# A change to a kernel

A Trainium2 kernel in raw Bass. Each change is traced through the code before it is run; then its result is given, and at the end why.

## The inputs

From the reference program:

~~~python
D_MODEL = 1024
BATCH = 1
SEQ = 256
DEPTH = 2
HEAD_DIM = 64
GROUP_HEADS = 4
GROUP_WIDTH = GROUP_HEADS * HEAD_DIM
N_GROUPS = 4
D_MIX = N_GROUPS * GROUP_WIDTH
NSA_HEADS = GROUP_HEADS
GDN_HEADS = GROUP_HEADS
MLSTM_HEADS = GROUP_HEADS
CMP_STRIDE = 16
CMP_BLOCK = 2 * CMP_STRIDE
CMP_HIDDEN = 256
SLC_BLOCK = 64
N_SLC = 16
N_LOCAL_SLC = 2
WINDOW = 512
Q_BLOCK = 128
FORCE = 1e6
N_BUCKETS = 32
MAX_DISTANCE = 128
SC_WIDTH = 3
GDN_CONV = 4
GDN_CHUNK = 64
MLSTM_CHUNK = 64
D_FF = 2816
N_SUBLAYERS = 3
EPS = 1e-6
D_IN = sum(s for _, s in IN_LAYOUT)
N_META = 16
N_EVEN = (DEPTH + 1) // 2
N_ODD = DEPTH // 2
LRU_WIDTH = D_MODEL // 2
LRU_HEADS = 4
LRU_HEAD_DIM = LRU_WIDTH // LRU_HEADS
CONV_WIDTH = 4
LRU_C = 8.0
MLA_HEADS = 8
MLA_NOPE = 64
MLA_ROPE = 32
MLA_V = 64
MLA_Q_RANK = D_MODEL // 4
MLA_KV_RANK = D_MODEL // 8
ATTN_BLOCK = 128
EVEN_IN = 2 * LRU_WIDTH + MLA_Q_RANK + MLA_KV_RANK + MLA_ROPE
EVEN_MIX = LRU_WIDTH + MLA_HEADS * MLA_V
RET_HEADS = 4
def setup_inputs(seed=0):
    out = dict(first_inputs(seed))
    for name, value in second_inputs(seed + 1).items():
        if name != "x":
            out[name + "_2"] = value
    return out
def setup_inputs(seed=0):
    import zlib
    import numpy as np
    out = dict(_drawn_inputs(seed))
    spreads = {}
    factors = {'norm_g': 3.759,
     'b_in': 3.134,
     'q_norm_g': 8.0,
     'k_norm_g': 8.0,
     'cmp_pos': 2.871,
     'gdn_A_log': 3.621,
     'gdn_norm_g': 8.0,
     'mlstm_norm_g': 8.0,
     'mix_norm_g': 7.314,
     'ev_conv_b_2': 3.943,
     'ev_b_rg_a_2': 47.018,
     'ev_b_rg_x_2': 26.474,
     'ev_q_norm_g_2': 8.0,
     'ev_kv_norm_g_2': 8.0}
    for name, (base, spread) in spreads.items():
        noise = np.random.default_rng([zlib.crc32(name.encode()), seed]).standard_normal(out[name].shape)
        drawn = base * np.exp(spread * noise) if base else spread * noise
        out[name] = jnp.asarray(drawn.astype(out[name].dtype))
    for name, factor in factors.items():
        out[name] = (out[name] * factor).astype(out[name].dtype)
    return out
~~~

## The kernel

This version passes the check below. Parts that the changes do not touch are left out, as marked.

~~~python
from collections import defaultdict
from contextlib import ExitStack
import numpy as np
import concourse.bass as bass
from concourse import mybir
F32 = mybir.dt.float32
ACT = mybir.ActivationFunctionType
ALU = mybir.AluOpType
AX = mybir.AxisListType
MUL, ADD, SUB, MAX, MIN = ALU.mult, ALU.add, ALU.subtract, ALU.max, ALU.min
P = 128
D = 1024
KD = D // P
T = 256
NMETA = 16
TA = T + NMETA
NL = 2
DH = 64
NH = 4
DFF = 2816
# ... lines 21 to 26 stand in the diff
NCMP = 15
ARENA = 31400
IN_SIZES = [("a_q", 256), ("a_k_cmp", 64), ("a_v_cmp", 64), ("a_k_slc", 64), ("a_v_slc", 64), ("a_k_win", 64),
# ... lines 30 to 37 left out
FEATURE_COLS = np.concatenate([IN_AT[n] for n in (
# ... lines 39 to 41 left out
TOKEN_COLS = np.concatenate([IN_AT[n] for n in (
# ... lines 43 to 46 left out
ADA_CHUNKS = 24 * KD // CB
UP_CHUNKS = 2 * FT * KD // CB
DOWN_CHUNKS = FT * KD // CB
# ... lines 50 to 56 stand in the diff
    at, o = {}, 0
    for n, w in widths:
        at[n] = (o, o + w)
# ... lines 60 to 66 left out
CONSTS, NC1 = columns([
    ("ident", P), ("ones", P), ("pair_ones", P), ("dup_lo", P), ("dup_hi", P), ("cum", P), ("half0", P),
    ("half1", P), ("future", P), ("cmp_valid", 2 * 16), ("buckets", 512), ("c", KD), ("eps", 1), ("eps_dh", 1),
# ... lines 70 to 113 left out
def blocks_t(w, cols=None):
    if cols is not None:
        w = w[:, cols]
    k, n = w.shape
    return w.reshape(k // P, P, n // P, P).transpose(2, 0, 1, 3).reshape(-1, P, P)
def blocks_m(w, width=4):
    k, n = w.shape
    g = n // (width * P)
    return w.reshape(k // P, P, g, width, P).transpose(2, 0, 3, 1, 4).reshape(-1, P, P)
def to_chunks(blocks):
    n = blocks.shape[0] // CB
    return blocks.reshape(n, CB, P, P).transpose(0, 2, 1, 3).reshape(n, P, CB * P)
def pair_up(w13):
    k, n = w13.shape
    return w13.reshape(k, 2, FT, P).transpose(0, 2, 1, 3).reshape(k, n)
def layout_layer(i, l):
    tok = np.zeros((D, 4 * P), np.float32)
# ... lines 131 to 146 stand in the diff
        lo, hi = LAYER_PARAMS[name]
        out[:a.shape[0], lo:hi] = a.reshape(a.shape[0], -1)
    twice = lambda a: np.concatenate([a, a], 0)
# ... lines 150 to 158 left out
    put("cmp_k_w2", np.concatenate([w2, w2], 2))
# ... lines 160 to 179 left out
NDECAY = 256 + 256 + 128
# ... lines 181 to 249 left out
class Ring:
# ... lines 251 to 253 left out
    def block(self, n=1):
        if self.blk == 0:
            self.pe.wait_ge(self.landed[self.pos], 16)
            self.pe.sem_clear(self.landed[self.pos])
# ... lines 258 to 260 left out
    def after(self, mm, signal=None):
# ... lines 262 to 268 left out
        if self.blk == CB:
            self.spent.append(self.pos)
            self.blk, self.pos = 0, (self.pos + 1) % R
    def flush(self):
        while self.spent:
            self.pe.drain().then_inc(self.free[self.spent.pop(0)], 1)
    def skip(self, n):
        self.pos = (self.pos + n) % R
class Steps:
    def __init__(self, names):
        self.names, self.n = names, 0
    def __call__(self, ins, name=None):
        self.n += 1
        if name is not None:
            assert name not in self.names, name
            self.names[name] = self.n
        return ins
    def mark(self, name):
# ... lines 287 to 295 stand in the diff
        def sem(name):
            return ctx.enter_context(nc.semaphore(name))
        ring = sb("ring", [P, R, CB * P])
# ... lines 299 to 303 left out
        csil = sb("csil", [P, KD])
        small = sb("small", [P, 1200])
        arena = sb("arena", [P, ARENA])
        bank = [ctx.enter_context(nc.psum_tensor(f"bank{b}", [P, 512], F32)) for b in range(8)]
        def K(name, lo=0, hi=None):
            a, b = CONSTS[name]
            return cst[:, a + lo:(b if hi is None else a + hi)]
# ... lines 311 to 326 left out
        A = Carve(arena, 0, ARENA)
# ... lines 328 to 334 left out
        Z = Carve(arena, z0, z0 + 6272)
        Nm, NTm, Xm, XTm = Z(8, P), Z(8, P), Z(8, P), Z(8, P)
        sT = Z(16, P)
        Z = Carve(arena, z0, z0 + 6272)
        hid = Z(FT, T)
        sil = Z(2, T)
        Z = Carve(arena, z0, z0 + 6272)
        Ot = Z(2, 2, 4, 65)
        Z = Carve(arena, z0, z0 + 6272)
        table_rows = Z(NH, 512)
        A.o = z0 + 6272
        prA = A(10, T)
        gates = prA[:, 0:4, :]
        cpad = A(6, 260)
        upad = A(2, 258)
# ... lines 350 to 356 stand in the diff
        TE = A(16, P)
# ... lines 358 to 363 stand in the diff
        gk, gv = A(2, T), A(2, T)
        O = Carve(arena, o0, o0 + 1024)(2, 8, DH)
        mk = A(2, T)
        vb, kbe = A(2, T), A(2, T)
# ... lines 368 to 373 stand in the diff
        C = Carve(small, 0, 1200)
        gs = C(2, NH, 3)
# ... lines 376 to 416 left out
        decay = M2(NH, NDECAY)
        ret, gr = M2(16, N2), M2(16, N2)
        sqr = Carve(arena, M2.o, ARENA)
# ... lines 420 to 430 left out
            return tb2[:, a + lo:(b if hi is None else a + hi)]
        ALL, REAL = slice(0, TA), slice(NMETA, TA)
# ... lines 433 to 438 stand in the diff
        silu_done = [sem(f"silu_done{b}") for b in range(2)]
        hid_done = sem("hidden_done")
        tensor_done, vector_done, scalar_done = sem("tensor_done"), sem("vector_done"), sem("scalar_done")
        consts_in, x_in, params_in, table_in = sem("consts_in"), sem("x_in"), sem("params_in"), sem("table_in")
        spill, back, out_done = sem("bias_spilled"), sem("bias_back"), sem("out_done")
        layer_done = sem("layer_done")
        meta_in, decay_in = sem("meta_in"), sem("decay_in")
        go = {e: sem(f"next_layer_{e}") for e in ("tensor", "vector", "scalar")}
        block = ctx.enter_context(nc.Block())
        def next_layer(eng, who):
            eng.drain().then_inc(layer_done, 1)
            eng.wait_ge(go[who], 1)
            eng.sem_clear(go[who])
        @block.sync
        def _(sp):
            sp.dma_start(cst[:, :], consts_d).then_inc(consts_in, 16)
            sp.dma_start(table33[0:33, :], table_d).then_inc(table_in, 16)
            sp.dma_start(xT[:, :, NMETA:TA], xT_d).then_inc(x_in, 16)
            sp.dma_start(xT[:, :, 0:NMETA], meta_d).then_inc(meta_in, 16)
            def load(s, index, stream=wstream):
                sp.wait_ge(free[s], 1)
                sp.sem_clear(free[s])
                sp.dma_start(ring[:, s, :], stream[index]).then_inc(landed[s], 16)
            with sp.Fori(0, NL) as l:
                with sp.Fori(0, LAYER_TURNS - 1) as turn:
                    for s in range(R):
                        load(s, l * LAYER_SLOTS + turn * R + s)
                for s in range(LAYER_CHUNKS - (LAYER_TURNS - 1) * R):
                    load(s, l * LAYER_SLOTS + (LAYER_TURNS - 1) * R + s)
            with sp.Fori(0, TURNS2) as turn:
                for s in range(R):
                    load(s, turn * R + s, wstream2)
            for s in range(CHUNKS2 - TURNS2 * R):
                load(s, TURNS2 * R + s, wstream2)
        @block.gpsimd
        def _(pool):
            for l in range(NL + 1):
                pool.wait_ge(layer_done, 3)
                for s in (layer_done, tensor_done, vector_done, scalar_done, params_in):
# ... lines 478 to 483 stand in the diff
            W = Ring(pe, ring, landed, free)
            for s in range(R):
                pe.sem_inc(free[s], 1)
            for b in range(2):
                pe.sem_inc(acc_free[b], 1)
            def claim(b):
                pe.wait_ge(acc_free[b], 1)
                pe.sem_clear(acc_free[b])
            def dense(out, rhs, kn, signal=None):
                for k in range(kn):
                    mm = pe.matmul(out, W.block(), rhs(k), start=k == 0, stop=k == kn - 1,
# ... lines 495 to 512 stand in the diff
                    pe.wait_ge(scalar_done, at[f"s_h{s}_{k}"])
                with pe.Fori(0, 2) as turn:
                    for j in range(FT // 2):
                        b = j % 2
                        claim(b)
                        dense(bank[b][:, 0:T], lambda k: hT[:, k, NMETA:TA], KD)
                        dense(bank[b][:, T:2 * T], lambda k: hT[:, k, NMETA:TA], KD, acc_act[b])
                    W.flush()
                pe.wait_ge(hid_done, 2)
                pe.sem_clear(hid_done)
                for m in range(KD):
# ... lines 524 to 530 stand in the diff
                return slice(64 * (h % 2), 64 * (h % 2) + 64)
            def project():
                for k in range(KD):
                    pe.wait_ge(scalar_done, at[f"s_h1_{k}"])
                for m in range(NFT):
# ... lines 536 to 541 stand in the diff
                    w = W.block(4)
                    for tt in range(2):
                        mm = pe.matmul(bank[tt][:, 0:NTC], hT[:, k, NMETA + tt * P:NMETA + (tt + 1) * P],
                                       w[:, 0:NTC], start=k == 0, stop=k == KD - 1)
                        if tt == 1:
                            W.after(mm, acc_dve[1] if k == KD - 1 else None)
# ... lines 548 to 553 stand in the diff
                for j in range(32):
                    w = W.block(2)
                    for u in range(2):
# ... lines 557 to 561 left out
                    W.after(mm)
                t(pe.drain().then_inc(tensor_done, 1), "t_hidc")
                W.flush()
# ... lines 565 to 646 left out
            def mix_norm(which, src0, b):
                pe.wait_ge(scalar_done, at[f"s_sqm{which}"])
                pe.matmul(bank[b][:, 0:T], K("ones"), sq[:, src0, :], start=True, stop=False)
                t(pe.matmul(bank[b][:, 0:T], K("ones"), sq[:, src0 + 1, :], start=False, stop=True).then_inc(tensor_done, 1),
                  f"t_ssm{which}")
            def recurrent():
# ... lines 653 to 738 left out
                for lv in range(1, NLEVEL):
# ... lines 740 to 750 left out
                    for n in range(2):
                        pe.wait_ge(vector_done, at[f"v_pm{lv}_{n}"])
# ... lines 753 to 755 left out
                        for side in range(lv == NLEVEL - 1, 2):
# ... lines 757 to 763 left out
                            t(mm.then_inc(tensor_done, 1), f"t_y{lv}_{n}_{side}")
# ... lines 765 to 783 left out
                for c in range(4):
# ... lines 785 to 811 left out
                    if hf == 1:
                        for hp in range(2):
# ... lines 814 to 819 left out
                            t(mm.then_inc(tensor_done, 1), f"t_in{tt}_{hp}")
# ... lines 821 to 833 left out
            def out_proj():
                pe.wait_ge(vector_done, at["v_y"])
                for m in range(KD):
                    b = m % 2
                    claim(b)
                    dense(bank[b][:, 0:T], lambda k: yT[:, k, :], KD, acc_dve[b])
                W.flush()
# ... lines 841 to 844 left out
                               start=True, stop=True)
            t(mm.then_inc(tensor_done, 1), "t_table")
            next_layer(pe, "tensor")
# ... lines 848 to 864 stand in the diff
                W.skip(LAYER_SLOTS - LAYER_CHUNKS)
                next_layer(pe, "tensor")
            t.n = 0
            x_of = lambda tok_: (lambda k: xT[:, k, tok_])
            def layer_norm(i):
# ... lines 870 to 872 left out
                for k in range(KD):
                    mm = pe.matmul(bank[7][:, 0:n], K("ones"), xT[:, k, tok_], start=k == 0, stop=k == KD - 1)
                t(mm.then_inc(tensor_done, 1), f"t_mean{i}")
                pe.wait_ge(scalar_done, at[f"s_xsq{i}"])
                for k in range(KD):
                    mm = pe.matmul(bank[7][:, 0:n], K("ones"), xsq2[:, k, 0:n], start=k == 0, stop=k == KD - 1)
                t(mm.then_inc(tensor_done, 1), f"t_var{i}")
                for k in range(KD):
                    pe.wait_ge(scalar_done, at[f"s_x{i}_{k}"])
            def mlp(i):
# ... lines 883 to 894 left out
                pe.sem_clear(hid_done)
# ... lines 896 to 900 left out
            def even_mixer():
# ... lines 902 to 909 left out
                t(pe.matmul(bank[3][:, 0:TA], K("ones"), xsq2[:, 2, :], start=True, stop=True).then_inc(tensor_done, 1), "t_ssp")
                pe.wait_ge(vector_done, at["v_xc"])
                for n in range(8):
# ... lines 913 to 919 left out
                    t(pe.drain().then_inc(tensor_done, 1), f"t_rg{n}")
# ... lines 921 to 933 left out
                t(pe.drain().then_inc(tensor_done, 1), "t_v2")
# ... lines 935 to 989 left out
            def odd_mixer():
# ... lines 991 to 997 left out
                for g in range(4):
# ... lines 999 to 1007 left out
                    t(pe.drain().then_inc(tensor_done, 1), f"t_vr{g}")
# ... lines 1009 to 1030 left out
                for h in range(NH):
                    pe.wait_ge(vector_done, at[f"v_sr{h}"])
                    for m in range(4):
                        b = 2 + m
                        if h:
                            pe.wait_ge(scalar_done, at[f"s_ret{h - 1}_{m}"])
# ... lines 1037 to 1044 left out
                        t(pe.matmul(o, vr[0:16, 0, vc_], sr[0:16, h, 0:N2], start=False, stop=True,
                                    skip_group_check=True).then_inc(tensor_done, 1), f"t_ret{h}_{m}")
# ... lines 1047 to 1067 left out
        def _(act):
            s = Steps(names)
            half_ = lambda h: slice(64 * (h % 2), 64 * (h % 2) + 64)
            def take(b):
                act.wait_ge(acc_act[b], 1)
                act.sem_clear(acc_act[b])
            def inv_sqrt(dst, src, scale, eps, name_ln=None, name=None):
                s(act.activation(dst, src, ACT.Ln, bias=eps, scale=scale).then_inc(scalar_done, 1), name_ln)
                act.wait_ge(scalar_done, s.n)
                s(act.activation(dst, dst, ACT.Exp, scale=-0.5).then_inc(scalar_done, 1), name)
            def adaln(i, prev):
                for hf in range(2):
                    if prev is not None:
                        act.wait_ge(vector_done, at[f"v_x{prev}_{hf}"])
# ... lines 1082 to 1088 stand in the diff
                    s(act.activation(h, h, ACT.Identity, bias=mod[:, i, k:k + 1]).then_inc(scalar_done, 1), f"s_h{i}_{k}")
            def ffn():
                with act.Fori(0, 2):
                    for j in range(FT // 2):
                        b = j % 2
                        take(b)
                        act.activation(sil[:, b, :], bank[b][:, 0:T], ACT.Silu).then_inc(silu_done[b], 1)
            def project():
                for m in range(NFT):
                    b = m % 2
                    take(b)
                    dst = prA[:, m, :] if m < 10 else cpad[:, m - 10, 3:3 + T] if m < 16 else prB[:, m - 16, :]
                    act.activation(dst, bank[b][:, 0:T], ACT.Identity, bias=LP("bias_f", m, m + 1))\
                        .then_inc(acc_free[b], 1)
                    if m in (3, 9, 15, 23):
                        s(act.drain().then_inc(scalar_done, 1), f"s_pr{m}")
            def nsa():
                s(act.activation(sq[:, 0:3, :], prA[:, 0:3, :], ACT.Square).then_inc(scalar_done, 1), "s_sq_nsa")
                act.wait_ge(tensor_done, at["t_ss_nsa"])
                s(act.activation(rstd[:, 0:2, :], bank[2][:, :], ACT.Ln, bias=K("eps_dh")).then_inc(scalar_done, 1))
                s(act.activation(rstd[:, 2, :], bank[3][:, 0:T], ACT.Ln, bias=K("eps"), scale=1.0 / DH).then_inc(scalar_done, 1), "s_ln_nsa")
                act.wait_ge(scalar_done, s.n)
                s(act.activation(rstd[:, 0:3, :], rstd[:, 0:3, :], ACT.Exp, scale=-0.5).then_inc(scalar_done, 1), "s_rs_nsa")
# ... lines 1112 to 1148 left out
            def recurrent():
# ... lines 1150 to 1162 left out
                s(act.activation(rstd[:, 0:2, :], bank[2][:, :], ACT.Ln, bias=K("eps_dh"), scale=float(DH)).then_inc(scalar_done, 1))
                s(act.activation(rstd[:, 2:4, :], bank[3][:, :], ACT.Ln, bias=K("eps")).then_inc(scalar_done, 1))
                act.wait_ge(scalar_done, s.n)
                s(act.activation(rstd, rstd, ACT.Exp, scale=-0.5).then_inc(scalar_done, 1), "s_rs_gdn")
# ... lines 1167 to 1197 left out
                for n in range(2):
                    s(act.activation(rstd[:, 2 * n:2 * n + 2, :], bank[2 + n][:, :], ACT.Ln, bias=K("eps"),
                                     scale=1.0 / DH).then_inc(scalar_done, 1))
                act.wait_ge(scalar_done, s.n)
                s(act.activation(rstd, rstd, ACT.Exp, scale=-0.5).then_inc(scalar_done, 1), "s_rs_o")
            act.wait_ge(consts_in, 16)
            act.activation(csil[:, :], K("c"), ACT.Silu)
# ... lines 1205 to 1207 left out
            act.drain()
            act.dma_start(scratch.rearrange("h p n -> p h n"), table_rows).then_inc(spill, 16)
            act.wait_ge(spill, 16)
            act.dma_start(bias, bass.AP(scratch.tensor, 128, [[511, P], [P * 512, NH], [1, 400]]))\
                .then_inc(back, 16)
            act.wait_ge(back, 16)
            act.wait_ge(x_in, 16)
            next_layer(act, "scalar")
            with act.Fori(0, NL) as l:
                s.n = 0
                act.dma_start(lp[:, :], params[l]).then_inc(params_in, 16)
                act.wait_ge(params_in, 16)
                adaln(0, None)
                ffn()
                adaln(1, 0)
                project()
                nsa()
                recurrent()
                adaln(2, 1)
                ffn()
                next_layer(act, "scalar")
            s.n = 0
            act.dma_start(tb2, tables2_d).then_inc(params_in, 16)
            act.wait_ge(params_in, 16)
            act.wait_ge(meta_in, 16)
            s(act.drain().then_inc(scalar_done, 1), "s_b2_in")
            def layer_norm(i):
# ... lines 1235 to 1239 left out
                inv_sqrt(lnr[:, 0:n], bank[7][:, 0:n], 1.0 / D, K("eps2"), None, f"s_lnr{i}")
                l, name = i // 2, "ln_mix_b" if i % 2 == 0 else "ln_mlp_b"
                for k in range(KD):
                    act.wait_ge(vector_done, at[f"v_ln{i}_{k}"])
                    x = xT[:, k, tok_]
                    s(act.activation(x, x, ACT.Identity, bias=TB2(name, 8 * l + k, 8 * l + k + 1)).then_inc(scalar_done, 1), f"s_x{i}_{k}")
# ... lines 1246 to 1255 left out
            def even_mixer():
                dsts = [recp[:, m, 3:3 + TA] for m in range(4)] + [gate2[:, m, :] for m in range(4)] + \
                    [pq[:, 0, :], pq[:, 1, :], pkv[:, 0, :], kpe[:, 0, :], kpe[:, 1, :]]
                for m in range(NEV):
# ... lines 1260 to 1262 left out
                    if m in (3, 12):
                        s(act.drain().then_inc(scalar_done, 1), f"s_ev{m}")
# ... lines 1265 to 1285 left out
                s(act.drain().then_inc(scalar_done, 1), "s_qk")
# ... lines 1287 to 1295 left out
                s(act.drain().then_inc(scalar_done, 1), "s_tnh")
# ... lines 1297 to 1319 left out
            def odd_mixer():
                for m in range(16):
# ... lines 1322 to 1327 left out
                    if m in (7, 15):
                        s(act.drain().then_inc(scalar_done, 1), f"s_od{m}")
# ... lines 1330 to 1339 left out
                s(act.drain().then_inc(scalar_done, 1), "s_gr")
                for h in range(NH):
                    for m in range(4):
                        act.wait_ge(tensor_done, at[f"t_ret{h}_{m}"])
# ... lines 1344 to 1346 left out
                        s(act.activation(ret[:, 4 * h + m, :], bank[2 + m][:, 0:N2], ACT.Copy).then_inc(scalar_done, 1), f"s_ret{h}_{m}")
# ... lines 1348 to 1353 left out
            act.dma_start(decay, decay_d.rearrange("p (h n) -> p h n", h=NH)).then_inc(decay_in, 16)
# ... lines 1355 to 1360 left out
            act.dma_start(out_d, xT[:, :, NMETA:TA]).then_inc(out_done, 16)
            act.wait_ge(out_done, 16)
        @block.vector
        def _(dve):
            v = Steps(names)
            tt_, ts_, stt = dve.tensor_tensor, dve.tensor_scalar, dve.scalar_tensor_tensor
# ... lines 1367 to 1374 stand in the diff
                v(stt(m[:, 8:16], m[:, 8:16], 1.0, LP("norm_g", 8 * i, 8 * i + 8), ADD, MUL).then_inc(vector_done, 1))
                if i != 1:
                    v(ts_(m[:, 16:24], m[:, 16:24], 0.5, None, MUL).then_inc(vector_done, 1))
                dve.wait_ge(vector_done, v.n)
            def adaln(i):
                dve.wait_ge(scalar_done, at[f"s_rs{i}"])
# ... lines 1381 to 1388 stand in the diff
                    stt(x, bank[b][:, 0:T], mod[:, i, 16 + m:17 + m], x, MUL, ADD).then_inc(acc_free[b], 1)
                    if m % 4 == 3:
                        v(dve.drain().then_inc(vector_done, 1), f"v_x{i}_{m // 4}")
            def ffn(i):
                with dve.Fori(0, 2) as turn:
                    for j in range(FT // 2):
                        b = j % 2
                        dve.wait_ge(silu_done[b], 1)
                        dve.sem_clear(silu_done[b])
# ... lines 1398 to 1404 stand in the diff
                    tt_(tok[:, b, :], bank[b][:, 0:NTC], LP("bias_t"), ADD).then_inc(acc_free[b], 1)
                v(dve.drain().then_inc(vector_done, 1), "v_tok")
            def nsa():
# ... lines 1408 to 1413 left out
                v(stt(prA[:, 0:2, :], prA[:, 0:2, :], LP("q_g"), rstd[:, 0:2, :], MUL, MUL).then_inc(vector_done, 1))
                v(stt(prA[:, 2, :], prA[:, 2, :], LP("k_g"), rstd[:, 2, :], MUL, MUL).then_inc(vector_done, 1), "v_kn")
                dve.wait_ge(scalar_done, at["s_gexp"])
                v(ts_(gs, gs, 1.0, None, ADD).then_inc(vector_done, 1))
# ... lines 1418 to 1421 left out
                v(stt(kc[:, 0:15], bank[5][:, 0:15], LP("k_g"), crs[:, 0:15], MUL, MUL).then_inc(vector_done, 1), "v_kc")
# ... lines 1423 to 1463 left out
                v(ts_(sums, sums, 1e-30, None, MAX).then_inc(vector_done, 1))
# ... lines 1465 to 1479 left out
            def short_conv():
                dve.wait_ge(scalar_done, at["s_pr9"])
                v(tt_(upad[:, :, 2:2 + T], prA[:, TCG:TCG + 2, :], prA[:, TX:TX + 2, :], MUL).then_inc(vector_done, 1))
                for j in range(3):
                    dve.wait_ge(vector_done, v.n)
                    for i in range(2):
                        y, u, w = yT[:, 2 + i, :], upad[:, i, j:j + T], LP("sc_w", 3 * i + j, 3 * i + j + 1)
                        v((ts_(y, u, w, None, MUL) if j == 0 else stt(y, u, w, y, MUL, ADD)).then_inc(vector_done, 1))
                dve.wait_ge(vector_done, v.n)
                v(tt_(yT[:, 2:4, :], yT[:, 2:4, :], prA[:, TB:TB + 2, :], MUL).then_inc(vector_done, 1), "v_yb")
            def gdn_conv():
                dve.wait_ge(scalar_done, at["s_pr15"])
                for j in range(4):
                    if j:
                        dve.wait_ge(vector_done, v.n)
                    for i in range(6):
                        y, u, w = cs[:, i, :], cpad[:, i, j:j + T], LP("gdn_w", 4 * i + j, 4 * i + j + 1)
                        v((ts_(y, u, w, None, MUL) if j == 0 else stt(y, u, w, y, MUL, ADD)).then_inc(vector_done, 1),
# ... lines 1498 to 1511 left out
            def recurrent():
# ... lines 1513 to 1588 left out
                for n in range(2):
                    x, nn = Xm[:, 4 * n:4 * n + 4, :], Nm[:, 4 * n:4 * n + 4, :]
                    v(stt(x, nn, -1.0, bc(K("level0"), 1, 4), MUL, MUL).then_inc(vector_done, 1))
                    dve.wait_ge(vector_done, v.n)
                    v(tt_(x, x, bc(K("ident"), 1, 4), ADD).then_inc(vector_done, 1), f"v_inv0_{n}")
                for n in range(2):
                    dve.wait_ge(scalar_done, at[f"s_nt{n}"])
                    x, nn = XTm[:, 4 * n:4 * n + 4, :], NTm[:, 4 * n:4 * n + 4, :]
                    v(stt(x, nn, -1.0, bc(K("level0T"), 1, 4), MUL, MUL).then_inc(vector_done, 1))
# ... lines 1598 to 1602 left out
                v(ts_(ks8[:, :, 4:8], ks8[:, :, 4:8], 0.125, None, MUL).then_inc(vector_done, 1))
# ... lines 1604 to 1614 left out
                for lv in range(1, NLEVEL):
                    for n in range(2):
                        dve.wait_ge(tensor_done, at[f"t_nx{lv}_{n}"])
                        v(tt_(Nm[:, 4 * n:4 * n + 4, :], bank[3 + n][:, :].rearrange("p (i j) -> p i j", i=4),
                              bc(K(f"level{lv}"), 1, 4), MUL).then_inc(vector_done, 1), f"v_pm{lv}_{n}")
                        if extra:
                            extra.pop(0)()
                    for n in range(2):
                        for side in range(lv == NLEVEL - 1, 2):
                            dve.wait_ge(tensor_done, at[f"t_y{lv}_{n}_{side}"])
# ... lines 1625 to 1628 left out
                for c in range(4):
# ... lines 1630 to 1648 left out
                    if hf == 1:
                        for hp in range(2):
                            dve.wait_ge(tensor_done, at[f"t_in{t_}_{hp}"])
# ... lines 1652 to 1656 left out
                for t_ in range(2):
                    v(dve.tensor_copy(O[:, t_, 0:4, :].rearrange("p (g a) d -> p a g d", a=2), Ot[:, t_, :, 0:2, 0:DH]).then_inc(vector_done, 1))
                    v(stt(den[:, t_], Ot[:, t_, :, 2:4, DH], -1.0, Ot[:, t_, :, 2:4, DH], MUL, MAX).then_inc(vector_done, 1))
# ... lines 1660 to 1669 left out
                v(ts_(gates[:, 2:4, :], gates[:, 2:4, :], 1.0, None, ADD).then_inc(vector_done, 1))
# ... lines 1671 to 1673 left out
                v(stt(yT[:, 4:6, :], OT[:, 0:2, :], LP("gdn_g"), rstd[:, 0:2, :], MUL, MUL).then_inc(vector_done, 1))
                v(stt(yT[:, 6:8, :], OT[:, 2:4, :], LP("mlstm_g"), rstd[:, 2:4, :], MUL, MUL).then_inc(vector_done, 1))
# ... lines 1676 to 1682 left out
            dve.wait_ge(consts_in, 16)
            dve.wait_ge(x_in, 16)
            next_layer(dve, "vector")
# ... lines 1686 to 1703 stand in the diff
                next_layer(dve, "vector")
            v.n = 0
            v(dve.memset(recp[:, :, 0:3], 0.0).then_inc(vector_done, 1))
            dve.wait_ge(scalar_done, at["s_b2_in"])
            def layer_norm(i):
# ... lines 1709 to 1712 left out
                v(stt(x, bc(bank[7][:, 0:n], 1, KD), -1.0 / D, x, MUL, ADD).then_inc(vector_done, 1), f"v_cen{i}")
                dve.wait_ge(scalar_done, at[f"s_lnr{i}"])
                l, name = i // 2, "ln_mix_g" if i % 2 == 0 else "ln_mlp_g"
                for k in range(KD):
                    x = xT[:, k, tok_]
                    v(stt(x, x, TB2(name, 8 * l + k, 8 * l + k + 1), lnr[:, 0:n], MUL, MUL).then_inc(vector_done, 1), f"v_ln{i}_{k}")
            def residual2(i):
                tok_ = ALL if i < 2 else REAL
                n = tok_.stop - tok_.start
                for m in range(KD):
# ... lines 1723 to 1725 left out
                    stt(x, x, RES_ALPHA, bank[b][:, 0:n], MUL, ADD).then_inc(acc_free[b], 1)
                v(dve.drain().then_inc(vector_done, 1), f"v_b{i}_1")
            def mlp(i):
                n = TA if i == 0 else N2
                def hidden(base, count):
                    for j in range(count):
                        b = j % 2
                        dve.wait_ge(silu_done[b], 1)
                        dve.sem_clear(silu_done[b])
                        tt_(hid2[:, base + j, 0:n], rel[:, b, 0:n], rel[:, b, 0:n], MUL).then_inc(acc_free[b], 1)
                    dve.drain().then_inc(hid_done, 1)
# ... lines 1737 to 1745 left out
            def even_mixer():
                lam = TB2("lam")
                v(stt(spa, lam, -1.0, lam, MUL, MAX).then_inc(vector_done, 1), "v_spa")
                dve.wait_ge(scalar_done, at["s_ev3"])
                for j in range(4):
                    dve.wait_ge(vector_done, v.n)
                    for m in range(4):
                        u, w = recp[:, m, j:j + TA], TB2("conv_w", 4 * m + j, 4 * m + j + 1)
                        if j == 0:
                            v(ts_(xc[:, m, :], u, w, TB2("conv_b", m, m + 1), MUL, ADD).then_inc(vector_done, 1))
                        else:
                            v(stt(xc[:, m, :], u, w, xc[:, m, :], MUL, ADD).then_inc(vector_done, 1), "v_xc" if (j, m) == (3, 3) else None)
                dve.wait_ge(scalar_done, at["s_rsp"])
                for m in range(2):
                    v(stt(pq[:, m, :], pq[:, m, :], TB2("q_g", m, m + 1), rs2[:, 0, :], MUL, MUL).then_inc(vector_done, 1))
                v(stt(pkv[:, 0, :], pkv[:, 0, :], TB2("kv_g"), rs2[:, 1, :], MUL, MUL).then_inc(vector_done, 1), "v_pn")
                dve.wait_ge(scalar_done, at["s_spe"])
                v(ts_(spc, lam, -1.0, 0.0, MUL, MAX).then_inc(vector_done, 1))
# ... lines 1764 to 1766 left out
                v(ts_(nspc, spc, 8.0, None, MUL).then_inc(vector_done, 1))
                v(ts_(spc, spc, -8.0, None, MUL).then_inc(vector_done, 1), "v_spc")
# ... lines 1769 to 1773 left out
                v(ts_(inp, tnh, 1.0, None, ADD).then_inc(vector_done, 1))
# ... lines 1775 to 1779 left out
                for i in range(8):
# ... lines 1781 to 1783 left out
                    v(stt(L2[:, i, :], bank[(5, 6, 7, 2, 3, 4, 5, 6)[i]][:, 0:416], QK_SCALE, TB2("mask"), MUL, ADD).then_inc(vector_done, 1),
# ... lines 1785 to 1830 left out
                v(dve.drain().then_inc(vector_done, 1), "v_yE")
# ... lines 1832 to 1844 left out
            def odd_mixer():
# ... lines 1846 to 1851 left out
                for h in range(NH):
                    ba, bb = ((2, 3), (5, 6))[h % 2]
                    dve.wait_ge(tensor_done, at[f"t_sr{h}"])
                    v(tt_(sr[0:16, h, 0:N2], bank[ba][0:16, 0:N2], decay[0:16, h, 0:N2], MUL).then_inc(vector_done, 1))
                    v(tt_(sr[:, h, N2:NDECAY], bank[bb][:, 0:384], decay[:, h, N2:NDECAY], MUL).then_inc(vector_done, 1), f"v_sr{h}")
# ... lines 1857 to 1875 left out
def kernel(**inputs):
    import concourse.bacc as bacc
    from concourse.bass_utils import run_bass_kernel_spmd as run
# ... lines 1879 to 1884 stand in the diff
        "table": np.concatenate([i["t5_table"], np.full((1, NH), -BIG, np.float32)]),
        "wstream2": layout_block2(i),
        "tables2": layout_tables2(i),
        "decay": decay_table(),
        "metaT": np.ascontiguousarray(i["meta_tokens_2"].T.reshape(KD, P, NMETA).transpose(1, 0, 2)),
    }
    def program(at, names):
        nc = bacc.Bacc("TRN2", target_bir_lowering=False, num_devices=1)
        io = {n: nc.dram_tensor(f"in_{n}", a.shape, F32, kind="ExternalInput").ap() for n, a in arrays.items()}
        io["scratch"] = nc.dram_tensor("scratch", (NH, P, 512), F32).ap()
        io["out"] = nc.dram_tensor("out_y", (P, KD, T), F32, kind="ExternalOutput").ap()
# ... lines 1896 to 1902 left out
~~~

## The check

Each version is built for the chip and then run in the instruction-level simulator with its race detector on. The run must end, and the outputs must be finite and agree with the reference within bounds. A version can fail by a data race, a semaphore race, a deadlock, NaN or inf, wrong values, a read of memory that it has not written, or a refusal by the build. The simulator fills memory that was never written with NaN and refuses most reads of bytes that still belong to an earlier tile.

## Change 1, to the kernel above

~~~diff
--- before.py
+++ after.py
@@ -21,6 +21,7 @@
 FT = DFF // P
 CB = 8
 R = 11
+RM = 6
 EPS = 1e-6
 EPS2 = 1e-5
 BIG = 1e30
@@ -50,7 +51,7 @@
 IN_CHUNKS = (NFT * KD + 4 * KD) // CB
 CMP_CHUNKS = 64 // CB
 OUT_CHUNKS = KD * KD // CB
-LAYER_CHUNKS = 3 * ADA_CHUNKS + 2 * (UP_CHUNKS + DOWN_CHUNKS) + IN_CHUNKS + CMP_CHUNKS + OUT_CHUNKS
+LAYER_CHUNKS = 2 * (UP_CHUNKS + DOWN_CHUNKS) + IN_CHUNKS + CMP_CHUNKS + OUT_CHUNKS
 LAYER_TURNS = -(-LAYER_CHUNKS // R)
 LAYER_SLOTS = LAYER_TURNS * R
 def columns(widths):
@@ -131,16 +132,15 @@
     tok[:, :NTC] = i["w_in"][l][:, TOKEN_COLS]
     cmp_w = np.concatenate([i["cmp_k_w1"][l].reshape(32, DH, 256), i["cmp_v_w1"][l].reshape(32, DH, 256)], 1)
     parts = [
-        blocks_t(i["ada_w"][l][:, 0:3 * D]),
         blocks_t(pair_up(i["ffn1_w13"][l])), blocks_t(i["ffn1_w2"][l]),
-        blocks_t(i["ada_w"][l][:, 3 * D:6 * D]),
         blocks_t(i["w_in"][l], FEATURE_COLS), blocks_m(tok),
         cmp_w.reshape(32, P, 2, P).transpose(0, 2, 1, 3).reshape(64, P, P),
-        blocks_t(i["ada_w"][l][:, 6 * D:9 * D]),
         blocks_t(i["w_out"][l]),
         blocks_t(pair_up(i["ffn2_w13"][l])), blocks_t(i["ffn2_w2"][l]),
         np.zeros(((LAYER_SLOTS - LAYER_CHUNKS) * CB, P, P), np.float32)]
     return to_chunks(np.concatenate(parts))
+def layout_modulation(i, l):
+    return to_chunks(blocks_m(i["ada_w"][l], CB))
 def layout_layer_params(i, l):
     out = np.zeros((P, NLP), np.float32)
     def put(name, a):
@@ -287,9 +287,9 @@
         assert name not in self.names, name
         self.names[name] = self.n
 def build_program(nc, io, at, names):
-    wstream, params, consts_d, xT_d, table_d, out_d, scratch, wstream2, tables2_d, decay_d, meta_d = (
+    wstream, params, consts_d, xT_d, table_d, out_d, scratch, wstream2, tables2_d, decay_d, meta_d, mod_stream = (
         io[n] for n in ("wstream", "params", "consts", "xT", "table", "out", "scratch", "wstream2", "tables2",
-                        "decay", "metaT"))
+                        "decay", "metaT", "mod_stream"))
     with ExitStack() as ctx:
         def sb(name, shape):
             return ctx.enter_context(nc.sbuf_tensor(name, shape, F32))
@@ -350,7 +350,9 @@
         prB = A(8, T)
         xsq = prB
         tok = A(2, NTC)
+        y0 = A.o
         yT = A(KD, T)
+        ada_acc = [arena[:, y0 + n * CB * P:y0 + (n + 1) * CB * P] for n in range(2)]
         sq = A(4, T)
         rstd = A(4, T)
         te0 = A.o
@@ -358,6 +360,7 @@
         OTsq = Carve(arena, te0, te0 + 2048)(4, T)
         N_ = Carve(arena, te0, te0 + 2048)
         kdup, PcT, cmp_in = N_(2, T), N_(NH, T), N_(32, 15)
+        mod_ring = arena[:, A.o:A.o + RM * CB * P].rearrange("p (s n) -> p s n", s=RM)
         cs = A(6, T)
         qkn = cs[:, 0:4, :]
         o0 = A.o
@@ -368,6 +371,7 @@
         kdec = A(2, 8, DH)
         U = A(2, NH, DH)
         wT = A(2, T)
+        assert A.o >= y0 + KD * T + RM * CB * P
         vn = A(2, 8, 65)
         S = A(4, 65)
         OT = sq
@@ -433,6 +437,8 @@
         pe_rows = lambda h: slice(64 * (h % 2) + 32 * ((h // 2) % 2), 64 * (h % 2) + 32 * ((h // 2) % 2) + 32)
         landed = [sem(f"ring_landed{s}") for s in range(R)]
         free = [sem(f"ring_free{s}") for s in range(R)]
+        mod_landed = [sem(f"modulation_ring_landed{s}") for s in range(RM)]
+        mod_free = [sem(f"modulation_ring_free{s}") for s in range(RM)]
         acc_free = [sem(f"acc_free{b}") for b in range(2)]
         acc_act = [sem(f"acc_full_for_scalar{b}") for b in range(2)]
         acc_dve = [sem(f"acc_full_for_vector{b}") for b in range(2)]
@@ -478,6 +484,13 @@
                     pool.sem_clear(s)
                 for e in ("tensor", "vector", "scalar"):
                     pool.sem_inc(go[e], 1)
+                if l < NL:
+                    with pool.Fori(0, 3 * ADA_CHUNKS // RM) as turn:
+                        for s in range(RM):
+                            pool.wait_ge(mod_free[s], 1)
+                            pool.sem_clear(mod_free[s])
+                            pool.dma_start(mod_ring[:, s, :], mod_stream[l * 3 * ADA_CHUNKS + turn * RM + s])\
+                                .then_inc(mod_landed[s], 16)
         @block.tensor
         def _(pe):
             t = Steps(names)
@@ -495,18 +508,16 @@
                                    skip_group_check=True)
                     W.after(mm, signal if k == kn - 1 else None)
                 return mm
-            def ada(s, busy):
-                if busy:
-                    pe.wait_ge(*busy)
-                for m in range(24):
-                    dense(bank[7][:, m:m + 1], lambda k: csil[:, k:k + 1], KD)
-                W.flush()
-                t(pe.drain().then_inc(tensor_done, 1), f"t_ada{s}")
+            def ada_sum(s, q):
+                pe.wait_ge(vector_done, at[f"v_ada{s}_{q}"])
+                for j in range(KD):
+                    mm = pe.matmul(bank[7][:, q * KD + j:q * KD + j + 1], ada_acc[q % 2][:, j * P:(j + 1) * P],
+                                   K("ones")[:, 0:1], start=True, stop=True)
+                t(mm.then_inc(tensor_done, 1), f"t_ada{s}_{q}")
             def adaln(s):
-                pe.wait_ge(vector_done, at[f"v_mod{s}"])
                 for k in range(KD):
                     pe.wait_ge(scalar_done, at[f"s_sq{s}_{k // 4}"])
-                    mm = pe.matmul(bank[7][:, 0:T], K("ones"), xsq[:, k, :], start=k == 0, stop=k == KD - 1)
+                    mm = pe.matmul(bank[6][:, 0:T], K("ones"), xsq[:, k, :], start=k == 0, stop=k == KD - 1)
                 t(mm.then_inc(tensor_done, 1), f"t_ss{s}")
             def ffn(s):
                 for k in range(KD):
@@ -524,7 +535,11 @@
                     b = m % 2
                     claim(b)
                     dense(bank[b][:, 0:T], lambda k: hid[:, k, :], FT, acc_dve[b])
+                    if s == 0 and m in (3, 6):
+                        ada_sum(1, m // 4)
                 W.flush()
+                if s == 0:
+                    ada_sum(1, 2)
             def norm_sum(name, b, lhs, src, n, w8=None):
                 t(pe.matmul(bank[b][:, 0:n], lhs, src, start=True, stop=True).then_inc(tensor_done, 1), name)
             def half(h):
@@ -536,6 +551,8 @@
                     b = m % 2
                     claim(b)
                     dense(bank[b][:, 0:T], lambda k: hT[:, k, NMETA:TA], KD, acc_act[b])
+                    if m in (10, 18):
+                        ada_sum(2, m // 9 - 1)
                 claim(0)
                 claim(1)
                 for k in range(KD):
@@ -548,6 +565,7 @@
                         elif k == KD - 1:
                             mm.then_inc(acc_dve[0], 1)
                 W.flush()
+                ada_sum(2, 2)
             def compress():
                 pe.wait_ge(vector_done, at["v_cmp_in"])
                 pe.wait_ge(scalar_done, at["s_ln_nsa"])
@@ -848,17 +866,16 @@
             with pe.Fori(0, NL):
                 t.n = 0
                 pe.wait_ge(params_in, 16)
-                ada(0, None)
                 adaln(0)
+                for q in range(3):
+                    ada_sum(0, q)
                 ffn(0)
-                ada(1, (scalar_done, at["s_ln0"]))
                 adaln(1)
                 project()
                 nsa()
                 mix_norm("a", 0, 2)
                 mix_norm("b", 2, 3)
                 recurrent()
-                ada(2, (vector_done, at["v_oi1"]))
                 out_proj()
                 adaln(2)
                 ffn(2)
@@ -1082,7 +1099,7 @@
                     ks = slice(4 * hf, 4 * hf + 4)
                     s(act.activation(xsq[:, ks, :], xT[:, ks, NMETA:TA], ACT.Square).then_inc(scalar_done, 1), f"s_sq{i}_{hf}")
                 act.wait_ge(tensor_done, at[f"t_ss{i}"])
-                inv_sqrt(rstd[:, 0, :], bank[7][:, 0:T], 1.0 / D, K("eps"), f"s_ln{i}", f"s_rs{i}")
+                inv_sqrt(rstd[:, 0, :], bank[6][:, 0:T], 1.0 / D, K("eps"), f"s_ln{i}", f"s_rs{i}")
                 for k in range(KD):
                     act.wait_ge(vector_done, at[f"v_hm{i}_{k}"])
                     h = hT[:, k, NMETA:TA]
@@ -1367,8 +1384,26 @@
             def take(b):
                 dve.wait_ge(acc_dve[b], 1)
                 dve.sem_clear(acc_dve[b])
+            def open_mod_ring():
+                for s in range(RM):
+                    dve.sem_inc(mod_free[s], 1)
+            def ada_chunk(i, c):
+                q, k = divmod(c, KD)
+                slot = c % RM
+                dve.wait_ge(mod_landed[slot], 16)
+                dve.sem_clear(mod_landed[slot])
+                if c == 2 * KD:
+                    dve.wait_ge(tensor_done, at[f"t_ada{i}_0"])
+                if k == 0:
+                    v(ts_(ada_acc[q % 2], mod_ring[:, slot, :], csil[:, 0:1], None, MUL).then_inc(vector_done, 1))
+                else:
+                    v(stt(ada_acc[q % 2], mod_ring[:, slot, :], csil[:, k:k + 1], ada_acc[q % 2], MUL, ADD)
+                      .then_inc(vector_done, 1), f"v_ada{i}_{q}" if k == KD - 1 else None)
+                dve.wait_ge(vector_done, v.n)
+                if c + RM < ADA_CHUNKS:
+                    dve.sem_inc(mod_free[slot], 1)
             def modulation(i):
-                dve.wait_ge(tensor_done, at[f"t_ada{i}"])
+                dve.wait_ge(tensor_done, at[f"t_ada{i}_2"])
                 m = mod[:, i, :]
                 v(tt_(m, bank[7][:, 0:24], LP("ada_b", 24 * i, 24 * i + 24), ADD).then_inc(vector_done, 1), f"v_mod{i}")
                 dve.wait_ge(vector_done, v.n)
@@ -1381,8 +1416,8 @@
                 for k in range(KD):
                     v(stt(hT[:, k, NMETA:TA], xT[:, k, NMETA:TA], mod[:, i, 8 + k:9 + k], rstd[:, 0, :], MUL, MUL).then_inc(vector_done, 1),
                       f"v_hm{i}_{k}")
-            def residual(i):
-                for m in range(KD):
+            def residual(i, tiles=range(KD)):
+                for m in tiles:
                     b = m % 2
                     take(b)
                     x = xT[:, m, NMETA:TA]
@@ -1398,7 +1433,15 @@
                         tt_(hid[:, turn * (FT // 2) + j, :], sil[:, b, :], bank[b][:, T:2 * T], MUL)\
                             .then_inc(acc_free[b], 1)
                     dve.drain().then_inc(hid_done, 1)
-                residual(i)
+                if i == 0:
+                    open_mod_ring()
+                if i == 2:
+                    residual(i)
+                    return
+                for m in range(KD):
+                    for c in range(3 * m, 3 * m + 3):
+                        ada_chunk(1, c)
+                    residual(i, [m])
             def tokens():
                 for b in range(2):
                     take(b)
@@ -1686,18 +1729,24 @@
             with dve.Fori(0, NL):
                 v.n = 0
                 dve.wait_ge(params_in, 16)
+                open_mod_ring()
+                for c in range(ADA_CHUNKS):
+                    ada_chunk(0, c)
                 modulation(0)
                 adaln(0)
                 ffn(0)
                 modulation(1)
                 adaln(1)
+                open_mod_ring()
+                for c in range(ADA_CHUNKS):
+                    ada_chunk(2, c)
                 tokens()
+                modulation(2)
                 nsa()
                 gdn_conv()
                 log_decays()
                 mix()
                 recurrent()
-                modulation(2)
                 residual(1)
                 adaln(2)
                 ffn(2)
@@ -1879,6 +1928,7 @@
     i = {k: np.asarray(v) for k, v in inputs.items()}
     arrays = {
         "wstream": np.concatenate([layout_layer(i, l) for l in range(NL)]),
+        "mod_stream": np.concatenate([layout_modulation(i, l) for l in range(NL)]),
         "params": np.stack([layout_layer_params(i, l) for l in range(NL)]),
         "consts": layout_consts(i["c"][0]),
         "xT": np.ascontiguousarray(i["x"][0].T.reshape(KD, P, T).transpose(1, 0, 2)),
~~~

### Trace

1. The diff, hunk by hunk.
- `RM = 6`; `LAYER_CHUNKS` drops `3 * ADA_CHUNKS`. The three ada parts leave `layout_layer`, and `layout_modulation` and the DRAM input `mod_stream` are new.
- Arena: `ada_acc` is laid over `yT`; `mod_ring` starts where `cs` starts; one assert.
- Semaphores: six `mod_landed` and six `mod_free`.
- Pool: a 12-turn loop loads `mod_ring`.
- PE: `ada` becomes `ada_sum` into bank 7 columns; `adaln` moves to bank 6 and loses its `v_mod` wait; calls are placed in `ffn`, `project` and the layer body.
- ACT: `inv_sqrt` reads bank 6.
- DVE: `open_mod_ring`, `ada_chunk`, `residual(i, tiles)`; `modulation(2)` moves to just after `tokens()`.

2. Weight ring count. `UP_CHUNKS` is 44, `DOWN_CHUNKS` 22, `IN_CHUNKS` (192+32)/8 = 28, and CMP and OUT are 8 each: 132+44 = 176 = 16·11. `LAYER_SLOTS` is therefore 176, the pad is an empty array and `W.skip(0)` does nothing. SP loads 15 turns of 11 and then 11 more. PE consumes 66+28+8+8+66 = 176 chunks and ends at position 0, where SP starts the next layer and `wstream2`. The ffn loop takes 22 chunks a trip, a multiple of 11, so its traced slots hold on both trips. Every remaining user flushes before the next begins. The count agrees.

3. Does `mod_stream` hold the right weights? `blocks_m(ada_w, 8)` orders blocks by (g, k, j) with g = 9 groups of 1024 columns, which gives 72 chunks per layer. Chunk i·24+q·8+k holds rows of k-tile k and columns of group 3i+q. Pool's index `l * 72 + turn * 6 + s` covers 0..71 and then 72..143. DVE multiplies by `csil[:, k:k+1]` and adds over k = 0..7. `ada_sum` takes `ada_acc[:, j*P:(j+1)*P]` as stationary with a column of ones, so bank 7 column q·8+j receives the sum over rows for that output tile. That is the old m = 0..23 order. The values match.

4. Operands. `ts_` and `stt` use fp32 SBUF tensors starting at partition 0 with a [P,1] scalar. The matmul is 128×128 by 128×1 into one bank. The Trainium skill's PSUM page says that `first_mm` clears bits over the bank but leaves data, so eight one-shot `start=True, stop=True` columns per group, 24 in all, keep one another's values. Nothing accumulates there.

5. Space. From `cs`: 1536, `gk` and `gv` 1024, `mk` 512, `vb` and `kbe` 1024, `kdec` 1024, `U` 512, `wT` 512, a total of 6144 = 6·1024. `mod_ring` ends exactly where `vn` begins, so `vn` and `S` are untouched. The assert is looser than this and holds. `ada_acc` is 2·1024 = 2048 words, all of `yT`. The arena does not grow.

6. `mod_free` and `mod_landed`. Opening gives six increments. `ada_chunk` frees for c+6 < 24, that is c = 0..17. That makes 24 permits for 24 loads, with four pool turns per i and 12 turns for three i. Could a reopened permit land on an uncleared one? Chunk 18+s lands only after pool waited on and cleared `mod_free[s]`, and DVE waited for that landing before the next `open_mod_ring`. Values stay at 0 or 1. DVE clears `mod_landed[slot]` before it grants the permit for the next DMA on that slot, and each slot has its own semaphore, as the DMA page asks. A permit follows `dve.wait_ge(vector_done, v.n)`, so the read has completed. These closings hold on any schedule.

7. Who else touches `mod_ring` while it is live? For i = 0, the previous layer's engines drained before `go`, and DVE opens after it. For i = 1, the hidden and down phases use `hid` and `sil` in the Z carve, elsewhere. For i = 2, ACT's `project` writes `prA`, `cpad` and `prB`, all below `cs`. DVE's `gdn_conv` into `cs` comes later on DVE, after its 24 reads. ACT's `nsa` first writes `sq`, then waits on `t_ss_nsa`, which PE issues after `ada_sum(2, 2)`, itself behind `v_ada2_2`. By then all chunks are consumed. Pre-loop memsets in left-out lines could only matter if they keep constants in those buffers; that is not printed.

8. `ada_acc` hazards. c = 16 rewrites half 0 and waits on `t_ada{i}_0`, the last of the eight matmuls on in-order PE. The next i begins after `modulation(i)` waited on `t_ada{i}_2`, which covers both halves. For i = 2, `modulation(2)` stands before `nsa()`, so PE has finished reading before DVE writes `yT` results. Each `stt` follows a wait on the previous write.

9. Deadlock in ffn(0)? DVE at m = 2 runs chunks 6..8 and sets `v_ada1_0`; it needs only residuals 0 and 1. PE waits for that after dense m = 3. DVE at m = 5 meets c = 16 and needs `t_ada1_0`, which PE issued after m = 3; residual 4, ahead of it, needs only dense 4. PE's wait after m = 6 needs chunk 15, also at DVE m = 5. The last `ada_sum(1, 2)` needs chunk 23 at m = 7, ahead of residual 7. No cycle forms. The indices 3//4 = 0 and 6//4 = 1 are right.

10. Deadlock elsewhere? At layer start PE's `adaln(0)` needs only ACT squares, then `ada_sum(0, 0)` meets DVE's c = 16. In `project`, m = 10 and m = 18 give q = 0 and 1; ACT empties the banks without DVE. The token matmuls claim banks ACT freed, and PE reaches `ada_sum(2, 2)` without needing `tokens()`. DVE then takes the token banks and waits on `t_ada2_2`.

11. Banks 6 and 7. Bank 6 in `adaln(1)` is read by ACT before `s_h1_k`, on which PE waits in `project`. In `adaln(2)` PE waits on `s_sq2_0`, behind the drained `v_x1_0`, so DVE's recurrent reads are over, and the `scalar_done` count covers ACT's. For bank 7, group i+1 follows `v_ada{i+1}_0`, which DVE issues after `modulation(i)` read the bank; thus the dropped `v_mod` and `s_ln0` waits are replaced. Might PE's `nsa` write bank 7 while `modulation(2)` reads it? The printed first consumers are banks 2 and 3, and `compress` waits on `v_cmp_in`, set later by DVE. The remaining PE lines of `nsa` are left out. The dropped `v_oi1` wait is covered by `v_y` in `out_proj`.

12. Weighing. Arithmetic, permits, ordering and the layout sums close. The riskiest new access is the bank 7 read in the moved `modulation(2)`; `dve.wait_ge(tensor_done, at[f"t_ada{i}_2"])` guards its start, and `v_cmp_in` appears to guard its end. The residual doubt lies in unprinted nsa lines and memsets. The expected result is a pass.

Verdict before the run: it passes the check (chance of passing: 82 in 100).

### Result

The version deadlocked.

~~~text
DeadlockException: Deadlock detected!
simulate(): machine quiescent with 17 timeline(s) still parked — deadlock:
  core 0 I-1117: parked on SemWait { wait: SyncWait { sync_type: semaphore, id: 135, ant_name: Some("acc_free1"), wait_mode: sem_ge_imm, wait_value: Some(1), wait_reg: None }, receive_overhead_ns: 12 }
  core 0 I-143: parked on SemWait { wait: SyncWait { sync_type: semaphore, id: 119, ant_name: Some("ring_free8"), wait_mode: sem_ge_imm, wait_value: Some(1), wait_reg: None }, receive_overhead_ns: 0 }
  core 0 I-545: parked on Pool's wait for descriptor-ring space: semaphore 127 is at 0 and must reach 288, the software DGE's count for a DMA issued earlier. If it was cleared without a dma_reset, or decremented other than by inc_swdge_sem(mode="sub"), Pool hangs here on hardware too.
  core 0 I-5497: parked on SemWait { wait: SyncWait { sync_type: semaphore, id: 144, ant_name: Some("vector_done"), wait_mode: sem_ge_imm, wait_value: Some(61), wait_reg: None }, receive_overhead_ns: 8 }
[cut]
~~~

## Trying a fix

Counting from `acc_free1` at 135, the semaphore list makes 127 `mod_landed[5]`. The message reports Pool waiting there for descriptor-ring space: 0, must reach 288. Since 288 = 18·16, and slot 5 is loaded 12 times per layer, that is its sixth load in layer 1. Pool's software DGE keeps a cumulative count, but `dve.sem_clear(mod_landed[slot])` in `ada_chunk` puts the semaphore back to 0, so the semaphore can never reach that count. Step 6 checked the permits and DVE's clears, but not Pool's count. Issuing `pool.dma_start` on a cleared semaphore set this off. `ring_free8`, `acc_free1` and `vector_done` 61 (`v_x0_1`) are likely waits downstream; the message is cut.

A repair needs an issuer without that count. SP could stall the weight ring; ACT already issues hardware-DGE loads and can interleave these. No other printed Pool DMA exists.

~~~diff
--- before.py
+++ after.py
@@ -485,11 +485,4 @@
                 for e in ("tensor", "vector", "scalar"):
                     pool.sem_inc(go[e], 1)
-                if l < NL:
-                    with pool.Fori(0, 3 * ADA_CHUNKS // RM) as turn:
-                        for s in range(RM):
-                            pool.wait_ge(mod_free[s], 1)
-                            pool.sem_clear(mod_free[s])
-                            pool.dma_start(mod_ring[:, s, :], mod_stream[l * 3 * ADA_CHUNKS + turn * RM + s])\
-                                .then_inc(mod_landed[s], 16)
         @block.tensor
         def _(pe):
@@ -1093,4 +1086,10 @@
                 act.wait_ge(scalar_done, s.n)
                 s(act.activation(dst, dst, ACT.Exp, scale=-0.5).then_inc(scalar_done, 1), name)
+            def mod_load(i, c):
+                slot = c % RM
+                act.wait_ge(mod_free[slot], 1)
+                act.sem_clear(mod_free[slot])
+                act.dma_start(mod_ring[:, slot, :], mod_stream[l * (3 * ADA_CHUNKS) + (i * ADA_CHUNKS + c)])\
+                    .then_inc(mod_landed[slot], 16)
             def adaln(i, prev):
                 for hf in range(2):
@@ -1099,4 +1098,7 @@
                     ks = slice(4 * hf, 4 * hf + 4)
                     s(act.activation(xsq[:, ks, :], xT[:, ks, NMETA:TA], ACT.Square).then_inc(scalar_done, 1), f"s_sq{i}_{hf}")
+                if i == 0:
+                    for c in range(ADA_CHUNKS):
+                        mod_load(0, c)
                 act.wait_ge(tensor_done, at[f"t_ss{i}"])
                 inv_sqrt(rstd[:, 0, :], bank[6][:, 0:T], 1.0 / D, K("eps"), f"s_ln{i}", f"s_rs{i}")
@@ -1118,4 +1120,6 @@
                     act.activation(dst, bank[b][:, 0:T], ACT.Identity, bias=LP("bias_f", m, m + 1))\
                         .then_inc(acc_free[b], 1)
+                    if m + RM < ADA_CHUNKS:
+                        mod_load(2, m + RM)
                     if m in (3, 9, 15, 23):
                         s(act.drain().then_inc(scalar_done, 1), f"s_pr{m}")
@@ -1237,5 +1241,9 @@
                 adaln(0, None)
                 ffn()
+                for c in range(ADA_CHUNKS):
+                    mod_load(1, c)
                 adaln(1, 0)
+                for c in range(RM):
+                    mod_load(2, c)
                 project()
                 nsa()
~~~

ACT's loads use hardware DGE, so clearing `mod_landed` no longer breaks a Pool count. The new risk is a cycle through ACT. Group 0 loads after the squares that PE needs; group 1 needs only PE and DVE; group 2 issues chunk 7 after tile 1, before PE waits at tile 10, and chunk 22 after tile 16, past `t_ada2_0`. Each group still makes 24 loads. Left-out buffer uses and layer 2 stages remain the doubt. Chance of passing: 80 in 100.

The patched version passed the check.

The run confirms that ACT issuing the copies ends the deadlock; the patched version was not run on a chip. The patch cures the fault: Pool no longer issues a DMA whose semaphore gets cleared. It gives up Pool as an independent issuer: ACT now waits on `mod_free` inside `adaln(0, None)`, before and after `adaln(1, 0)`, and inside `project`. The try's sentence that a repair needs an issuer without that count is too strict: the message excepts a clear with a `dma_reset` and a decrement by `inc_swdge_sem(mode="sub")`, and neither was tried here. No run tested one hunk alone.

## Why change 1 failed

The rule that decides the case is in the message: Pool waits for descriptor-ring space by the completion count of a DMA it issued earlier, and a clear without a `dma_reset` breaks that count; the message says that hardware hangs too. The DMA page of the Trainium skill describes the software DGE's rings in an SBUF carveout, and says that hardware DGE has none.

Before the change the ada weights came through the SP ring. `pe.sem_clear(self.landed[self.pos])` is the same habit there, but it clears the semaphore of a hardware-DGE copy.

The trace in hindsight. Step 6 went wrong. It noted that "DVE clears `mod_landed[slot]` before it grants the permit" and closed with "These closings hold on any schedule". Its permit counts are right, but it assumed that DVE was the only one to wait on `mod_landed`, and did not ask what follows from Pool issuing the DMA. Step 9's "No cycle forms" and step 10 counted only waits written in the code, so they missed Pool's own wait for ring space. Step 12 then took "permits, ordering" as closed and named the bank 7 read as the riskiest new access, although the Pool copies were new as well.

Two printed facts marked the place. The kernel's other printed loads go through `sp.dma_start` or `act.dma_start`, while `pool.dma_start` is new here. A Pool DMA builds its descriptors in rings, whose reuse had to be checked over 144 loads. The trace could know of the rings from the skill; how their reuse is counted came with the message.

To carry over. When a change issues DMAs from Pool, check whether anything clears their completion semaphores without a `dma_reset`, or decrements them other than by `inc_swdge_sem(mode="sub")`: Pool's reclaim of descriptor-ring space counts on them, so a clear pattern that works for SP or ACT copies can hang Pool.
